# A change to a kernel

A Trainium2 kernel in Tile. Each change is traced through the code before it is run; then its result is given, and at the end why.

## The inputs

From the reference program:

~~~python
D_MODEL = 1024
BATCH = 1
SEQ = 256
DEPTH = 1
D_MIX = D_MODEL
ATT_WIDTH = D_MIX // 2
POOL_WIDTH = D_MIX - ATT_WIDTH
HEAD_DIM = 64
N_HEADS = ATT_WIDTH // HEAD_DIM
IDX_HEADS = 4
IDX_DIM = 64
IDX_ROPE_DIM = 32
INDEX_TOPK = 256
POOL_WINDOWS = (2, 4, 8, 16)
N_POOL_GROUPS = len(POOL_WINDOWS)
POOL_CH = POOL_WIDTH // N_POOL_GROUPS
D_FF = 2816
ROPE_THETA = 10000.0
NORM_EPS = 1e-6
Q_BLOCK = 128
IN_SPLITS = (ATT_WIDTH, ATT_WIDTH, ATT_WIDTH, IDX_HEADS * IDX_DIM, IDX_DIM, IDX_HEADS, POOL_WIDTH)
IN_COLS = sum(IN_SPLITS)
CHUNK = 128
A_WIDTH = D_MODEL
A_HEADS = 8
A_HEAD_DIM = A_WIDTH // A_HEADS
B_WIDTH = D_MODEL
B_GROUPS = 16
B_GROUP_DIM = B_WIDTH // B_GROUPS
CONV_WIDTH = 3
D_FF_2 = ((8 * D_MODEL // 3 + 127) // 128) * 128
N_IN = 2 * A_WIDTH + 3 * B_WIDTH + 2 * D_MODEL
EPS = 1e-6
_drawn_inputs = setup_inputs
def setup_inputs(seed=0):
    out = dict(first_inputs(seed))
    for name, value in second_inputs(seed + 1).items():
        if name != "x":
            out[name + "_2"] = value
    return out
def setup_inputs(seed=0):
    import zlib
    import numpy as np
    out = dict(_drawn_inputs(seed))
    spreads = {}
    factors = {'ffn1_norm': 2.995,
     'q_norm': 8.0,
     'k_norm': 8.0,
     'ffn2_norm': 6.077,
     'sgu_norm_2': 36.528,
     'sgu_b_2': 33.128,
     'ffn2_norm_2': 29.32,
     'pool_scale': 3.932,
     'ffn1_norm_2': 8.0,
     'mix_norm_2': 4.77}
    for name, (base, spread) in spreads.items():
        noise = np.random.default_rng([zlib.crc32(name.encode()), seed]).standard_normal(out[name].shape)
        drawn = base * np.exp(spread * noise) if base else spread * noise
        out[name] = __import__('jax').numpy.asarray(drawn.astype(out[name].dtype))
    for name, factor in factors.items():
        out[name] = (out[name] * factor).astype(out[name].dtype)
    return out
~~~

## The kernel

This version passes the check below.

~~~python
from contextlib import ExitStack, contextmanager
import numpy as np
import concourse.bacc as bacc
import concourse.bass as bass
import concourse.tile as tile
from concourse import mybir
from concourse.bass_utils import run_bass_kernel_spmd
F32 = mybir.dt.float32
F32R = mybir.dt.float32r
AF = mybir.ActivationFunctionType
ALU = mybir.AluOpType
AX = mybir.AxisListType
PSUM = bass.MemoryType.PSUM
P = 128
T = 256
D = 1024
KD = D // P
FF = 2816
KF = FF // P
HD = 64
NH = 8
EPS = 1e-6
NORMS = ("ffn1_norm", "mix_norm", "ffn2_norm", "ffn1_norm_2", "mix_norm_2", "ffn2_norm_2", "final_norm_2")
WINDOWS = (2, 4, 8, 16)
TOPK = 64
NEG = -3.0e38
TAKEN = -3.3e38
TAKEN_EDGE = -3.2e38
MASKED = -1.0e30
WARM = 14
ORDER = (
    ((2, 2, 0, 1, 0, 0, 1, 0, 0, 1, 0, 0, 1), (("s", 1), ("p", 2), ("p", 5))),
    ((0, 1, 0, 0, 1, 0, 0, 1, 0, 0, 1), (("s", 3), ("p", 4))),
)
class Block:
    def __init__(self, ctx, tc, a, out):
        self.tc, self.nc, self.a, self.out = tc, tc.nc, a, out
        pool = lambda name, bufs, **k: ctx.enter_context(tc.tile_pool(name=name, bufs=bufs, **k))
        self.const = pool("const", 1)
        self.raw = pool("raw", 2)
        self.wsp = pool("wsp", 3)
        self.big = pool("big", 1)
        self.work = pool("work", 2)
        self.small = pool("small", 4)
        self.psum = pool("psum", 1, space=PSUM)
        self.banks = 0
        self.turn = self.spare = False
        self.late = []
    def bank(self, tag, shape=(P, 512)):
        return self.psum.tile(list(shape), F32, tag=tag, name=tag, bufs=4)
    def ps(self, shape=(P, 512)):
        self.banks += 1
        return self.bank("acc" if self.banks % 8 < 4 else "tmp", shape)
    def weights(self, src):
        self.turn = not self.turn and self.spare
        raw = self.block() if self.turn else self.raw.tile([P, 2048], F32, tag="raw", name="raw")
        raw = raw[:, : src.shape[1]]
        self.nc.sync.dma_start(raw, src)
        return self.parts(raw)
    def parts(self, raw):
        hi = self.wsp.tile([P, 2048], F32R, tag="whi", name="whi")[:, : raw.shape[1]]
        lo = self.wsp.tile([P, 2048], F32R, tag="wlo", name="wlo")[:, : raw.shape[1]]
        self.split(hi, lo, raw)
        return hi, lo
    def split(self, hi, lo, x):
        self.nc.scalar.activation(hi, x, AF.Copy)
        self.nc.vector.tensor_tensor(lo, x, hi.bitcast(F32), op=ALU.subtract)
    def mm3(self, ps, a, b, start, stop):
        mm = self.nc.tensor.matmul
        mm(ps, lhsT=a[0], rhs=b[0], start=start, stop=False)
        mm(ps, lhsT=a[0], rhs=b[1], start=False, stop=False)
        mm(ps, lhsT=a[1], rhs=b[0], start=False, stop=stop)
    def both(self, x):
        return x[:, 0, :], x[:, 1, :]
    def mm(self, ps, a, b, start=True, stop=True):
        self.nc.tensor.matmul(ps, lhsT=a, rhs=b, start=start, stop=stop)
    def rsqrt(self, out, in_, scale):
        n = in_.shape[1]
        v = self.small.tile([P, 32], F32, tag="var", name="var")[:, :n]
        self.nc.vector.tensor_scalar(v, in_, scale, EPS, op0=ALU.mult, op1=ALU.add)
        self.nc.gpsimd.tensor_tensor(out, v, self.mhalf[:, :n], op=ALU.pow)
    @contextmanager
    def stage(self, blocks, spare=False):
        with self.tc.tile_pool(name="blocks", bufs=blocks) as self.blocks:
            self.spare = spare
            yield
            self.turn = self.spare = False
    def flush(self, passed=99):
        late, self.late = self.late, []
        for n, f in late:
            if n > passed:
                self.late.append((n - passed, f))
            else:
                f()
    def later(self, f, n=1):
        self.late.append((n, f))
    def rows(self, accs, w, x, k0, nk, last, n=512, tiles=(0, 1)):
        for t in tiles:
            for k in range(k0, k0 + nk):
                s = slice((k - k0) * n, (k - k0) * n + n)
                self.mm3(accs[t][:, :n], self.both(x[:, k, :, t * P : t * P + P]), (w[0][:, s], w[1][:, s]), k == 0, k == last)
    def token_major(self, accs, src, n, c):
        self.rows(accs, self.weights(src[c]), self.hT, 4 * c, 4, KD - 1, n)
    def combined(self, dst, x):
        tt = self.nc.vector.tensor_tensor
        whole = self.block().rearrange("p (k t) -> p k t", t=T)
        tt(whole, x[:, :, 0, :].bitcast(F32), x[:, :, 1, :].bitcast(F32), op=ALU.add)
        (x11, x21), (x12, x22) = [[whole[:, 4 * c : 4 * c + 4, t * P : t * P + P] for t in range(2)] for c in range(2)]
        s = self.block().rearrange("p (k t) -> p k t", t=P)
        s1, s2, s3, s4 = [s[:, 4 * i : 4 * i + 4, :] for i in range(4)]
        tt(s1, x21, x22, op=ALU.subtract)
        tt(s2, x11, s1, op=ALU.subtract)
        tt(s3, x21, x11, op=ALU.subtract)
        tt(s4, x12, s2, op=ALU.subtract)
        self.split(dst[:, :, 0, :], dst[:, :, 1, :], s)
    def block(self, src=None):
        b = self.blocks.tile([P, 2048], F32, tag="block", name="block")
        if src is not None:
            self.nc.sync.dma_start(b, src)
        return b
    def quad(self, pool, b, x, xc):
        nc, tt = self.nc, self.nc.vector.tensor_tensor
        of_x = lambda c, t: lambda k: self.both(x[:, 4 * c + k, :, t * P : t * P + P])
        of_xc = lambda i: lambda k: self.both(xc[:, 4 * i + k, :, :])
        def product(left, w):
            ps = self.bank("tmp")
            for k in range(4):
                c = slice(k * 512, k * 512 + 512)
                self.mm3(ps, left(k), (w[0][:, c], w[1][:, c]), k == 0, k == 3)
            return ps
        p = lambda tag: pool.tile([P, 512], F32, tag=tag, name=tag)
        def copy(ps, tag):
            y = p(tag)
            nc.scalar.activation(y, ps, AF.Copy)
            return y
        more = lambda w, src: nc.gpsimd.dma_start(w, src, accum_op=ALU.add)
        (b11, b12), (b21, b22) = b
        w11, w12, w22, w21 = self.block(b11), self.block(b12), self.block(b22), self.block(b21)
        more(w12, b22)
        y11 = copy(product(of_x(0, 0), self.parts(w11)), "p1")
        more(w11, b12)
        yield
        p7 = copy(product(of_xc(2), self.parts(w12)), "p7")
        yield
        y12 = copy(product(of_xc(3), self.parts(w22)), "p3")
        yield
        y21 = p("p2")
        tt(y21, product(of_x(1, 0), self.parts(w21)), y11, op=ALU.add)
        y11, v = y21, y11
        yield
        p5 = copy(product(of_xc(0), self.parts(w11)), "p5")
        yield
        tt(w11, w11, w22, op=ALU.add)
        tt(v, product(of_xc(1), self.parts(w11)), v, op=ALU.subtract)
        tt(p7, p7, v, op=ALU.add)
        tt(v, v, p5, op=ALU.add)
        tt(p5, p7, p5, op=ALU.add)
        tt(y12, y12, v, op=ALU.add)
        yield
        tt(w11, w11, w21, op=ALU.add)
        tt(p7, product(of_x(1, 1), self.parts(w11)), p7, op=ALU.subtract)
        return [y11, p7], [y12, p5]
    def turned(self, dst, x, k):
        for t in range(2):
            n = x[t].shape[1] // P
            pt = self.bank("tmp", (P, 4, P))
            for i in range(n):
                self.nc.tensor.transpose(pt[:, i, :], x[t][:, i * P : i * P + P], self.ident)
            s = slice(t * P, t * P + P)
            self.split(dst[:, k : k + n, 0, s], dst[:, k : k + n, 1, s], pt[:, :n, :])
    def gain(self, norm, k):
        return self.gains[:, NORMS.index(norm) * KD + k :][:, :1]
    def feed(self, k, x, norm):
        g = self.gain(norm, k)
        hi, lo = self.both(self.hT[:, k, :, :])
        self.nc.scalar.activation(hi, x, AF.Copy, scale=g)
        self.nc.vector.scalar_tensor_tensor(lo, x, g, hi.bitcast(F32), op0=ALU.mult, op1=ALU.subtract)
    def squares(self, t, f):
        if f == 0:
            self.sq = self.small.tile([P, 2, 2], F32, tag="sq", name="sq") if t == 0 else self.sq
        junk = self.work.tile([P, 512], F32, tag="junk", name="junk", bufs=1)
        self.nc.scalar.activation(junk, self.X[t][:, f * 512 : f * 512 + 512], AF.Square, accum_out=self.sq[:, f, t : t + 1])
    def rstd(self):
        tot = self.small.tile([P, 2], F32, tag="tot", name="tot")
        self.nc.vector.tensor_tensor(tot, self.sq[:, 0, :], self.sq[:, 1, :], op=ALU.add)
        r = self.small.tile([P, 2], F32, tag="rstd", name="rstd")
        self.rsqrt(r, tot, 1.0 / D)
        return r
    def row(self, r):
        pr = self.ps()
        for t in range(2):
            dg = self.m2.tile([P, P], F32, tag="dg", name="dg", bufs=2)
            self.nc.vector.tensor_scalar(dg, self.ident, r[:, t : t + 1], None, op0=ALU.mult)
            self.mm(pr[:, t * P : t * P + P], self.ones, dg)
        R = self.m2.tile([P, T], F32, tag="R", name="R", bufs=2)
        self.nc.scalar.activation(R, pr[:, :T], AF.Copy)
        return R
    def add(self, accs, f, scale, following, tiles=(0, 1)):
        nc = self.nc
        s = slice(f * 512, f * 512 + 512)
        for t in tiles:
            x = self.X[t][:, s]
            nc.vector.scalar_tensor_tensor(x, accs[t], scale, x, op0=ALU.mult, op1=ALU.add)
        if following is None:
            return
        for t in tiles:
            self.squares(t, f)
        if following == "final_norm_2":
            return
        if f == 0:
            self.hT = self.big.tile([P, KD, 2, T], F32R, tag="hT", name="hT")
        def pair(k):
            pt = self.bank("tmp", (P, 2, T))
            for i in range(2):
                for t in range(2):
                    nc.tensor.transpose(pt[:, i, t * P : t * P + P], self.X[t][:, (k + i) * P : (k + i) * P + P], self.ident)
            for i in range(2):
                self.feed(k + i, pt[:, i, :], following)
        for k in (4 * f, 4 * f + 2):
            self.later(lambda k=k: pair(k))
    def warm_up(self):
        ps = self.bank("tmp")
        for _ in range(WARM):
            self.mm(ps[:, :P], self.ones, self.ones)
    def cold_start(self, accs, src):
        nc, a = self.nc, self.a
        self.hT = self.big.tile([P, KD, 2, T], F32R, tag="hT", name="hT")
        for c in range(2):
            w = []
            for i in range(2):
                raw = self.block()
                hi = self.wsp.tile([P, 2048], F32R, tag="whi", name="whi")
                lo = self.wsp.tile([P, 2048], F32R, tag="wlo", name="wlo")
                w.append((raw, hi, lo))
            for i, k in [(i, k) for k in range(4) for i in range(2)] if c == 0 else [(i, k) for i in range(2) for k in range(4)]:
                kd, s = 4 * c + k, slice(k * 512, k * 512 + 512)
                raw, hi, lo = w[i]
                if i == 0 and k % 2 == 0:
                    xT = self.work.tile([P, 2, T], F32, tag="pr", name="xT", bufs=4)
                    nc.sync.dma_start(xT, a["xT"][:, kd : kd + 2, :])
                (nc.scalar if kd + i == 0 else nc.sync).dma_start(raw[:, s], src[i, c][:, s])
                if kd + i == 0:
                    first = self.small.tile([P, 1], F32, tag="tot1", name="first")
                    nc.scalar.activation(first, self.ones[:, :1], AF.Silu)
                if i == 0:
                    self.feed(kd, xT[:, k % 2, :], "ffn1_norm")
                self.split(hi[:, s], lo[:, s], raw[:, s])
                for t in range(2):
                    self.mm3(accs[i][t], self.both(self.hT[:, kd, :, t * P : t * P + P]), (hi[:, s], lo[:, s]), kd == 0, kd == KD - 1)
                if c == 1 and i == 0 and k == 3:
                    nc.sync.dma_start(self.ident, a["ident"])
                    for t in range(2):
                        nc.sync.dma_start(self.X[t], a["x"][t])
        for t in range(2):
            for f in range(2):
                self.squares(t, f)
    def ffn(self, n, following, first=False):
        nc, a = self.nc, self.a
        gu, d, d_end = a[f"gu{n}"], a[f"d{n}"], a[f"de{n}"]
        with self.stage(4), self.tc.tile_pool(name="act", bufs=1) as pool:
            act = pool.tile([P, KF, 2, T], F32R, tag="act", name="act")
            xc = pool.tile([P, 16, 2, P], F32R, tag="xc", name="xc")
            r = None
            def gated(j, gs, us):
                prs = []
                for t in range(2):
                    w = gs[t].shape[1]
                    sg = self.work.tile([P, 512], F32, tag="sg", name="sg")[:, :w]
                    nc.scalar.activation(sg, gs[t], AF.Silu, scale=r[:, t : t + 1])
                    pr = self.work.tile([P, 512], F32, tag="pr", name="pr", bufs=4)[:, :w]
                    nc.vector.scalar_tensor_tensor(pr, us[t], r[:, t : t + 1], sg, op0=ALU.mult, op1=ALU.mult)
                    prs.append(pr)
                self.later(lambda: self.turned(act, prs, 4 * j), 2)
            two = lambda: [self.bank("acc") for _ in range(2)]
            def plain(j):
                G = two()
                self.token_major(G, gu[2 * j], 512, 0)
                yield
                self.token_major(G, gu[2 * j], 512, 1)
                if j < 5:
                    yield
                    U = two()
                    self.token_major(U, gu[2 * j + 1], 512, 0)
                    yield
                    self.token_major(U, gu[2 * j + 1], 512, 1)
                    gated(j, G, U)
                else:
                    gated(j, [x[:, :T] for x in G], [x[:, T:] for x in G])
            def seven(j):
                gated(j, *(yield from self.quad(pool, [[gu[2 * j + i, c] for i in range(2)] for c in range(2)], self.hT, xc)))
            G, U = two(), two()
            if first:
                self.cold_start((G, U), gu)
            else:
                self.token_major(G, gu[0], 512, 0)
                self.flush()
                self.token_major(U, gu[1], 512, 0)
                self.flush()
                self.token_major(G, gu[0], 512, 1)
            r = self.rstd()
            if not first:
                self.token_major(U, gu[1], 512, 1)
            gated(0, G, U)
            for order, blocks in ORDER:
                steps = [seven(j) if kind == "s" else plain(j) for kind, j in blocks]
                for n, i in enumerate(order):
                    next(steps[i], None)
                    if n == 0 and order is ORDER[0][0]:
                        self.combined(xc, self.hT)
                    self.flush(2 - (blocks[i][0] == "s"))
            down = lambda f, c: self.weights(d[f, c] if c < 5 else d_end[f])
            for f in range(2):
                accs = two()
                split = f == 1 and following == "final_norm_2"
                for c in range(4 if split else 6):
                    self.rows(accs, down(f, c), act, 4 * c, 4 if c < 5 else 2, KF - 1)
                    self.flush(2)
                if split:
                    ws = [down(f, c) for c in (4, 5)]
                    for t in range(2):
                        for c in (4, 5):
                            self.rows(accs, ws[c - 4], act, 4 * c, 4 if c < 5 else 2, KF - 1, tiles=[t])
                        self.add(accs, f, 0.5, following, [t])
                else:
                    self.add(accs, f, 0.5, following)
    def rope(self, dst, src, C, S, heads, half):
        nc = self.nc
        t1 = self.m1.tile([P, heads, 2 * half], F32, tag="rope1", name="rope1", bufs=2)
        nc.vector.tensor_tensor(t1, src, C[:, None, :].to_broadcast([P, heads, 2 * half]), op=ALU.mult)
        t2 = self.m1.tile([P, heads, 2 * half], F32, tag="rope2", name="rope2", bufs=2)
        for i in range(2):
            o, s = slice(i * half, i * half + half), slice(half - i * half, 2 * half - i * half)
            nc.vector.tensor_tensor(t2[:, :, o], src[:, :, s], S[:, None, o].to_broadcast([P, heads, half]), op=ALU.mult)
        nc.vector.tensor_tensor(dst, t1, t2, op=ALU.add)
    def mixer1_tables(self):
        nc, a, c1 = self.nc, self.a, self.c1
        load = lambda name, shape, engine=None: self.load(c1, name, shape, engine)
        self.cosi, self.sini = load("cosi", [P, 2, 32]), load("sini", [P, 2, 32])
        cosq, sinq = load("cosq", [P, 2, 64]), load("sinq", [P, 2, 64])
        self.causal, self.ncausal = load("causal", [P, 2, T], nc.gpsimd), load("ncausal", [P, 2, T], nc.gpsimd)
        self.band, self.pw = load("band", [P, 4, 384], nc.gpsimd), load("pool_w", [P, 4, P], nc.gpsimd)
        self.pscale = load("pool_scale", [P, 4], nc.gpsimd)
        self.tabs = {}
        for n in ("q", "k"):
            g = c1.tile([P, HD], F32, tag=f"{n}g", name=f"{n}g")
            nc.sync.dma_start(g, a[f"{n}_norm"].to_broadcast([P, HD]))
            C = c1.tile([P, 2, HD], F32, tag=f"{n}C", name=f"{n}C")
            S = c1.tile([P, 2, HD], F32, tag=f"{n}S", name=f"{n}S")
            nc.vector.tensor_tensor(C, cosq, g[:, None, :].to_broadcast([P, 2, HD]), op=ALU.mult)
            for i in range(2):
                o, s = slice(i * 32, i * 32 + 32), slice(32 - i * 32, 64 - i * 32)
                nc.vector.tensor_tensor(S[:, :, o], sinq[:, :, o], g[:, None, s].to_broadcast([P, 2, 32]), op=ALU.mult)
            self.tabs[n] = (C, S)
    def mixer1(self, following):
        nc, a = self.nc, self.a
        NI = 324
        order = [0, 2, 4, 6, 1, 3, 5, 7]
        accs = {}
        def products(name, c, n=512):
            if c == 0:
                accs[name] = [self.ps() for _ in range(2)]
            self.token_major(accs[name], a[f"w_{name}"], n, c)
        products("idx", 0, NI)
        self.flush()
        products("q", 0)
        products("idx", 1, NI)
        rt = self.rstd()
        self.mixer1_tables()
        rr = self.small.tile([P, 2], F32, tag="rr", name="rr")
        nc.vector.tensor_tensor(rr, rt, rt, op=ALU.mult)
        nc.vector.tensor_scalar(rr, rr, 1.0 / HD, None, op0=ALU.mult)
        qiT, wi = [], []
        kiT = self.m1.tile([P, T], F32, tag="kiT", name="kiT")
        for t in range(2):
            r, pi = rt[:, t : t + 1], accs["idx"][t]
            R = self.m1.tile([P, NH, HD], F32, tag="ro", name="R", bufs=2)
            nc.scalar.activation(R[:, 0:5, :], pi[:, 0:320].rearrange("p (h d) -> p h d", d=HD), AF.Copy, scale=r)
            w = self.m1.tile([P, 4], F32, tag="wi", name="wi", bufs=2)
            nc.vector.tensor_scalar(w, pi[:, 320:324], r, 0.5 * HD ** -0.5, op0=ALU.mult, op1=ALU.mult)
            wi.append(w)
            self.rope(R[:, 0:5, 0:32], R[:, 0:5, 0:32], self.cosi[:, t, :], self.sini[:, t, :], 5, 16)
            nc.vector.tensor_copy(R[:, 5, :], R[:, 4, :])
            pt = self.ps((P, 3, P))
            for i in range(3):
                nc.tensor.transpose(pt[:, i, :], R[:, 2 * i : 2 * i + 2, :].rearrange("p h d -> p (h d)"), self.ident)
            qT = self.m1.tile([P, 2, P], F32, tag="qiT", name="qiT", bufs=2)
            nc.scalar.activation(qT, pt[:, 0:2, :], AF.Copy)
            nc.scalar.activation(kiT[:, t * P : t * P + P], pt[:, 2, :], AF.Copy)
            qiT.append(qT)
        products("q", 1)
        left = []
        for t in range(2):
            n = P * (t + 1)
            acc = self.m1.tile([P, T], F32, tag="score", name="score", bufs=2)[:, :n]
            for h in range(4):
                s = slice((h % 2) * HD, (h % 2) * HD + HD)
                pr = self.ps()
                self.mm(pr[:, :n], qiT[t][s, h // 2, :], kiT[s, :n])
                rel = self.m1.tile([P, T], F32, tag="rel", name="rel", bufs=2)[:, :n]
                nc.scalar.activation(rel, pr[:, :n], AF.Relu)
                if h == 0:
                    nc.scalar.activation(acc, rel, AF.Copy, scale=wi[t][:, 0:1])
                else:
                    nc.vector.scalar_tensor_tensor(acc, rel, wi[t][:, h : h + 1], acc, op0=ALU.mult, op1=ALU.add)
            nc.vector.tensor_tensor(acc, acc, self.causal[:, t, :n], op=ALU.min)
            left.append(acc)
        def take(t, rounds):
            for _ in range(rounds):
                m8 = self.small.tile([P, 8], F32, tag="m8", name="m8")
                nc.vector.max(m8, left[t])
                new = self.m1.tile([P, T], F32, tag=f"left{t}", name="left", bufs=2)[:, : left[t].shape[1]]
                nc.vector.match_replace(new, m8, left[t], TAKEN)
                left[t] = new
        rounds = TOPK // 8
        take(0, rounds)
        products("k", 0)
        take(1, rounds // 2)
        def heads(n):
            rs, ros = [], []
            for t in range(2):
                src = accs[n][t].rearrange("p (h d) -> p h d", d=HD)
                ss = self.small.tile([P, NH], F32, tag="ss8", name="ss8")
                for h in range(NH):
                    sq = self.m1.tile([P, HD], F32, tag="sqh", name="sqh", bufs=2)
                    nc.scalar.activation(sq, src[:, h, :], AF.Square, accum_out=ss[:, h : h + 1])
                r = self.small.tile([P, NH], F32, tag=f"r8{n}", name="r8")
                self.rsqrt(r, ss, rr[:, t : t + 1])
                ro = self.m1.tile([P, NH, HD], F32, tag="ro", name="ro", bufs=2)
                self.rope(ro, src, self.tabs[n][0][:, t, :], self.tabs[n][1][:, t, :], NH, 32)
                nc.vector.tensor_scalar(r, r, rt[:, t : t + 1], HD ** -0.5 if n == "q" else 1.0, op0=ALU.mult, op1=ALU.mult)
                if n == "k":
                    for h in range(NH):
                        nc.scalar.activation(ro[:, h, :], ro[:, h, :], AF.Copy, scale=r[:, h : h + 1])
                rs.append(r)
                ros.append(ro)
            return rs, ros
        qk = self.m1.tile([P, 2, 4, T], F32, tag="qk", name="qk")
        def turn(n, ros):
            dT = qk[:, n == "k", :, :]
            for t in range(2):
                pt = self.ps((P, 4, P))
                for i in range(4):
                    nc.tensor.transpose(pt[:, i, :], ros[t][:, 2 * i : 2 * i + 2, :].rearrange("p h d -> p (h d)"), self.ident)
                nc.scalar.activation(dT[:, :, t * P : t * P + P], pt, AF.Copy)
            return dT
        rq, ros = heads("q")
        products("k", 1)
        take(1, rounds - rounds // 2)
        bias = []
        for t in range(2):
            n = P * (t + 1)
            b = self.m1.tile([P, T], F32, tag="bias", name="bias", bufs=2)[:, :n]
            nc.vector.scalar_tensor_tensor(b, left[t], TAKEN_EDGE, self.ncausal[:, t, :n], op0=ALU.is_gt, op1=ALU.max)
            nc.vector.tensor_scalar(b, b, MASKED, None, op0=ALU.mult)
            bias.append(b)
        qT = turn("q", ros)
        def values(n):
            v = self.m1.tile([P, 2, 512], F32, tag=f"{n}s", name=f"{n}s")
            for t in range(2):
                if n == "v":
                    nc.scalar.activation(v[:, t, :], accs[n][t], AF.Copy, scale=rt[:, t : t + 1])
                else:
                    nc.vector.tensor_scalar(v[:, t, :], accs[n][t], rt[:, t : t + 1], None, op0=ALU.mult)
            return v
        _, ros = heads("k")
        products("v", 0)
        products("v", 1)
        kT = turn("k", ros)
        V = values("v")
        products("u", 0)
        Es, sums = [], []
        for t in range(2):
            n = P * (t + 1)
            per = 512 // n
            L = self.m1.tile([P, NH, n], F32, tag=f"L{t}", name="L")
            mx = self.small.tile([P, NH], F32, tag="mx", name="mx")
            for h0 in range(0, NH, per):
                pl = self.ps((P, per, n))
                for i in range(per):
                    h = order[h0 + i]
                    s = slice((h % 2) * HD, (h % 2) * HD + HD)
                    self.mm(pl[:, i, :], qT[s, h // 2, t * P : t * P + P], kT[s, h // 2, :n])
                for i in range(per):
                    nc.vector.tensor_tensor_reduce(L[:, h0 + i, :], pl[:, i, :], bias[t], 1.0, NEG, ALU.add, ALU.max, mx[:, h0 + i : h0 + i + 1])
            for i in range(2):
                m = mx[:, 4 * i : 4 * i + 4]
                nc.vector.scalar_tensor_tensor(m, m, -1.0, rq[t][:, i::2], op0=ALU.mult, op1=ALU.mult)
            sm = self.small.tile([P, NH], F32, tag="sm", name="sm")
            for h in range(NH):
                nc.scalar.activation(L[:, h, :], L[:, h, :], AF.Exp, bias=mx[:, h : h + 1],
                                     scale=rq[t][:, order[h] : order[h] + 1], accum_out=sm[:, h : h + 1])
            Es.append(L)
            sums.append(sm)
        products("u", 1)
        U = values("u")
        mT = [None, self.m1.tile([P, 4, 2, T], F32R, tag="qk", name="mT")]
        def means():
            pls = []
            for i in range(2):
                pp = self.ps((P, 2, T))
                for j in range(2):
                    g = 2 * i + j
                    c = slice(g * P, g * P + P)
                    self.mm(pp[:, j, :], U[:, 0, c], self.band[:, g, 0:T], True, False)
                    self.mm(pp[:, j, P:T], U[:, 1, c], self.band[:, g, T : T + P], False, True)
                pl = self.m1.tile([P, 2, T], F32, tag="pl", name="pl", bufs=2)
                nc.scalar.activation(pl, pp, AF.Copy)
                pls.append(pl)
            return pls
        def pooled(pls):
            for g in range(4):
                p2 = self.ps()
                self.mm(p2[:, :T], self.pw[:, g, :], pls[g // 2][:, g % 2, :])
                hi, lo = self.both(mT[1][:, g, :, :])
                scale = self.pscale[:, g : g + 1]
                nc.scalar.activation(hi, p2[:, :T], AF.Copy, scale=scale)
                nc.vector.scalar_tensor_tensor(lo, p2[:, :T], scale, hi.bitcast(F32), op0=ALU.mult, op1=ALU.subtract)
        def project(half, f):
            accs = [self.ps() for _ in range(2)]
            w = self.weights(a["w_out"][2 * half + f])
            for t in range(2):
                self.rows(accs, w, mT[half], 0, 4, 3, tiles=[t])
                self.flush()
            self.add(accs, f, 1.0, None if half else following)
        ETs = self.big.tile([P, 3 * NH, P], F32, tag="hT", name="ETs")
        def turned(t):
            E = Es[t]
            ET = ETs[:, 8 * t : 16 + 8 * t, :]
            blocks = [(h, b) for h in range(NH) for b in range(t + 1)]
            for i0 in range(0, len(blocks), 4):
                pt = self.ps((P, 4, P))
                for i in range(4):
                    h, b = blocks[i0 + i]
                    nc.tensor.transpose(pt[:, i, :], E[:, h, b * P : b * P + P], self.ident)
                if i0 % 8:
                    nc.vector.tensor_copy(ET[:, i0 : i0 + 4, :], pt)
                else:
                    nc.scalar.activation(ET[:, i0 : i0 + 4, :], pt, AF.Copy)
            return ET
        def attend(t, ET):
            rc = self.small.tile([P, 4, 2], F32, tag="rc", name="rc")
            nc.vector.reciprocal(rc.rearrange("p i j -> p j i"), sums[t].rearrange("p (j i) -> p j i", i=4))
            rc = rc.rearrange("p i j -> p (i j)")
            po = self.ps((P, NH, HD))
            for h in range(NH):
                hd = order[h]
                for b in range(t + 1):
                    self.mm(po[:, hd, :], ET[:, h * (t + 1) + b, :], V[:, b, hd * HD : hd * HD + HD], b == 0, b == t)
            O = self.m1.tile([P, NH, HD], F32, tag="ro", name="O", bufs=2)
            nc.vector.tensor_tensor(O, po, rc[:, :, None].to_broadcast([P, NH, HD]), op=ALU.mult)
            return O
        def out(t, O):
            pt = self.ps((P, 4, P))
            for i in range(4):
                nc.tensor.transpose(pt[:, i, :], O[:, 2 * i : 2 * i + 2, :].rearrange("p h d -> p (h d)"), self.ident)
            s = slice(t * P, t * P + P)
            self.split(mT[0][:, :, 0, s], mT[0][:, :, 1, s], pt)
        ET = turned(0)
        pls = means()
        O = attend(0, ET)
        pooled(pls)
        ET = turned(1)
        mT[0] = self.m1.tile([P, 4, 2, T], F32R, tag="L1", name="mT")
        project(1, 0)
        out(0, O)
        O = attend(1, ET)
        project(1, 1)
        out(1, O)
        project(0, 0)
        project(0, 1)
    def mixer2_tables(self):
        load = lambda name, shape: self.load(self.c2, name, shape, self.nc.gpsimd)
        self.sw, self.sb, self.cw = load("sgu_w", [P, 8, P]), load("sgu_b", [P, 8]), load("conv_w", [P, 8, 3])
        self.sn = self.c2.tile([P, D], F32, tag="sn", name="sn")
        self.nc.gpsimd.dma_start(self.sn, self.a["sgu_norm"].to_broadcast([P, D]))
    def mixer2(self, following):
        nc, a, m2 = self.nc, self.a, self.m2
        def halves(name, f, accs, x, flush=False):
            for c in range(2):
                self.rows(accs, self.weights(a[name][f, c]), x, 4 * c, 4, KD - 1)
                if flush and c == 0:
                    self.flush()
        gv = m2.tile([P, 2, D], F32, tag="gv", name="gv")
        pv = [[self.ps() for _ in range(2)] for _ in range(2)]
        for f in range(2):
            self.rows(pv[f], self.weights(a["w_v2"][f, 0]), self.hT, 0, 4, KD - 1)
            self.flush()
        for f in range(2):
            self.rows(pv[f], self.weights(a["w_v2"][f, 1]), self.hT, 4, 4, KD - 1)
            if f == 0:
                rt = self.rstd()
                self.mixer2_tables()
                sw, sn, cw, sb = self.sw, self.sn, self.cw, self.sb
            for t in range(2):
                nc.scalar.activation(gv[:, t, f * 512 : f * 512 + 512], pv[f][t], AF.Gelu_apprx_tanh, scale=rt[:, t : t + 1])
        for t in range(2):
            ss = self.small.tile([P, 2], F32, tag="ss", name="ss")
            for f in range(2):
                junk = self.work.tile([P, 512], F32, tag="junk", name="junk", bufs=1)
                nc.scalar.activation(junk, gv[:, t, f * 512 : f * 512 + 512], AF.Square, accum_out=ss[:, f : f + 1])
            tot = self.small.tile([P, 1], F32, tag="tot1", name="tot")
            nc.vector.tensor_tensor(tot, ss[:, 0:1], ss[:, 1:2], op=ALU.add)
            r = self.small.tile([P, 1], F32, tag="r1", name="r1")
            self.rsqrt(r, tot, 1.0 / D)
            nc.vector.scalar_tensor_tensor(gv[:, t, :], gv[:, t, :], r, sn, op0=ALU.mult, op1=ALU.mult)
        R = self.row(rt)
        R2 = m2.tile([P, T], F32, tag="R2", name="R2")
        nc.vector.tensor_tensor(R2, R, R, op=ALU.mult)
        def scaled(ps, by):
            x = self.m2.tile([P, T], F32, tag="gn", name="gn", bufs=2)
            nc.vector.tensor_tensor(x, ps[:, :T], by, op=ALU.mult)
            return x
        def column(w, i):
            ps = self.ps()
            for k in range(KD):
                s = slice(i * D + k * P, i * D + k * P + P)
                self.mm3(ps[:, :T], (w[0][:, s], w[1][:, s]), self.both(self.hT[:, k, :, :]), k == 0, k == KD - 1)
            return ps
        yb = m2.tile([P, KD, 2, T], F32R, tag="yb", name="yb")
        for j in range(KD):
            w = self.weights(a["w_cx"][j])
            if j % 2 == 0:
                wb = self.weights(a["w_b2"][j // 2])
            gc = scaled(column(w, 0), R2)
            px = column(w, 1)
            tt = m2.tile([P, T + 2], F32, tag="tt", name="tt", bufs=2)
            nc.gpsimd.memset(tt[:, 0 : T + 2 : T + 1], 0.0)
            nc.vector.tensor_tensor(tt[:, 1 : T + 1], px[:, :T], gc, op=ALU.mult)
            cv = m2.tile([P, T], F32, tag="cv", name="cv", bufs=2)
            nc.vector.tensor_scalar(cv, tt[:, 0:T], cw[:, j, 0:1], None, op0=ALU.mult)
            for i in (1, 2):
                nc.vector.scalar_tensor_tensor(cv, tt[:, i : i + T], cw[:, j, i : i + 1], cv, op0=ALU.mult, op1=ALU.add)
            pb = column(wb, j % 2)
            z = m2.tile([P, T], F32, tag="zb", name="z", bufs=2)
            nc.vector.tensor_tensor(z, scaled(pb, R), cv, op=ALU.mult)
            self.split(yb[:, j, 0, :], yb[:, j, 1, :], z)
        ya = m2.tile([P, KD, 2, T], F32R, tag="ya", name="ya")
        def spatial(f):
            pu = [self.ps() for _ in range(2)]
            halves("w_u2", f, pu, self.hT, flush=True)
            zs = []
            for t in range(2):
                u = self.work.tile([P, 512], F32, tag="sg", name="u")
                nc.scalar.activation(u, pu[t], AF.Gelu_apprx_tanh, scale=rt[:, t : t + 1])
                pg = self.ps((P, 4, P))
                for i in range(4):
                    self.mm(pg[:, i, :], sw[:, 4 * f + i, :], gv[:, t, (4 * f + i) * P : (4 * f + i) * P + P])
                z = self.work.tile([P, 512], F32, tag="pr", name="z", bufs=4)
                for i in range(4):
                    s = slice(i * P, i * P + P)
                    nc.vector.scalar_tensor_tensor(z[:, s], pg[:, i, :], sb[:, 4 * f + i : 4 * f + i + 1], u[:, s], op0=ALU.add, op1=ALU.mult)
                zs.append(z)
            self.later(lambda: self.turned(ya, zs, 4 * f))
        spatial(0)
        spatial(1)
        mT = [m2.tile([P, 4, 2, T], F32R, tag=tag, name="mT") for tag in ("gv", "mT")]
        for f in range(2):
            parts = []
            for name, proj, y in (("w_gb2", "w_pb2", yb), ("w_ga2", "w_pa2", ya)):
                pg = [self.ps() for _ in range(2)]
                halves(name, f, pg, self.hT, flush=True)
                ss = []
                for t in range(2):
                    s = m2.tile([P, 512], F32, tag="s", name="s", bufs=3)
                    nc.scalar.activation(s, pg[t], AF.Sigmoid, scale=rt[:, t : t + 1])
                    ss.append(s)
                py = [self.ps() for _ in range(2)]
                halves(proj, f, py, y)
                for t in range(2):
                    m = self.work.tile([P, 512], F32, tag="pr", name="m", bufs=4)
                    nc.vector.tensor_tensor(m, py[t], ss[t], op=ALU.mult)
                    parts.append(m)
            for t in range(2):
                nc.vector.tensor_tensor(parts[t], parts[t], parts[2 + t], op=ALU.add)
            self.later(lambda parts=parts, f=f: self.turned(mT[f], parts[:2], 0))
        accs = [[self.ps() for _ in range(2)] for _ in range(2)]
        for f in range(2):
            for c in range(2):
                w = self.weights(a["w_out_2"][f, c])
                for t in range(2):
                    for k in range(4):
                        c4 = slice(k * 512, k * 512 + 512)
                        self.mm3(accs[f][t], self.both(mT[c][:, k, :, t * P : t * P + P]), (w[0][:, c4], w[1][:, c4]),
                                 k + c == 0, k + 4 * c == KD - 1)
                if c == 0:
                    self.flush()
            self.add(accs[f], f, 1.0, following)
    def load(self, pool, name, shape, engine=None):
        t = pool.tile(shape, F32, tag=name, name=name)
        (engine or self.nc.sync).dma_start(t, self.a[name])
        return t
    def run(self):
        nc, a, tc = self.nc, self.a, self.tc
        self.ones = self.const.tile([P, P], F32, name="ones")
        nc.gpsimd.memset(self.ones, 1.0)
        self.mhalf = self.const.tile([P, 32], F32, name="mhalf")
        nc.gpsimd.memset(self.mhalf, -0.5)
        self.X = [self.const.tile([P, D], F32, name=f"X{t}") for t in range(2)]
        self.gains = self.load(self.const, "gains", [P, len(NORMS) * KD], nc.scalar)
        self.ident = self.const.tile([P, P], F32, name="ident")
        self.warm_up()
        self.ffn(1, "mix_norm", first=True)
        with self.stage(2, True), tc.tile_pool(name="c1", bufs=1) as self.c1, tc.tile_pool(name="m1", bufs=1) as self.m1:
            self.mixer1("ffn2_norm")
        self.ffn(2, "ffn1_norm_2")
        self.ffn(3, "mix_norm_2")
        with self.stage(2, True), tc.tile_pool(name="c2", bufs=1) as self.c2, tc.tile_pool(name="m2", bufs=1) as self.m2:
            self.mixer2("ffn2_norm_2")
        self.ffn(4, "final_norm_2")
        fg = self.raw.tile([P, 2048], F32, tag="raw", name="fg")[:, :D]
        nc.sync.dma_start(fg, a["final"].to_broadcast([P, D]))
        for t in range(2):
            y = self.raw.tile([P, 2048], F32, tag="raw", name="y")[:, :D]
            tot = self.small.tile([P, 1], F32, tag="tot1", name="tot")
            nc.vector.tensor_tensor(tot, self.sq[:, 0, t : t + 1], self.sq[:, 1, t : t + 1], op=ALU.add)
            r = self.small.tile([P, 1], F32, tag="r1", name="r1")
            self.rsqrt(r, tot, 1.0 / D)
            for f in range(2):
                s = slice(f * 512, f * 512 + 512)
                nc.vector.tensor_tensor(y[:, s], self.X[t][:, s], fg[:, s], op=ALU.mult)
            for f in range(2):
                s = slice(f * 512, f * 512 + 512)
                if f:
                    nc.vector.tensor_scalar(y[:, s], y[:, s], r, None, op0=ALU.mult)
                else:
                    nc.scalar.activation(y[:, s], y[:, s], AF.Copy, scale=r)
                (nc.scalar if f == 0 and t == 1 else nc.sync).dma_start(self.out[t * P : t * P + P, s], y[:, s])
def _constants():
    pos = np.arange(T, dtype=np.float32)
    def tables(half):
        inv = np.float32(10000.0) ** (-np.arange(half, dtype=np.float32) / np.float32(half))
        ang = pos[:, None] * inv[None, :].astype(np.float32)
        c, s = np.cos(ang).astype(np.float32), np.sin(ang).astype(np.float32)
        rows = lambda z: np.ascontiguousarray(z.reshape(2, P, 2 * half).transpose(1, 0, 2))
        return rows(np.concatenate([c, c], 1)), rows(np.concatenate([-s, s], 1))
    out = {"ident": np.eye(P, dtype=np.float32)}
    out["cosi"], out["sini"] = tables(16)
    out["cosq"], out["sinq"] = tables(32)
    seen = (np.arange(T)[None, :] <= np.arange(T)[:, None]).reshape(2, P, T).transpose(1, 0, 2)
    out["causal"] = np.where(seen, np.float32(-NEG), np.float32(NEG)).astype(np.float32)
    out["ncausal"] = np.where(seen, 0.0, 1.0).astype(np.float32)
    s, t = np.arange(T)[:, None], np.arange(T)[None, :]
    band = np.zeros((4, T, T), np.float32)
    for g, w in enumerate(WINDOWS):
        inside = (s <= t) & (s > t - w)
        band[g] = np.where(inside, np.float32(1.0) / np.minimum(t + 1, w).astype(np.float32), 0.0) - (s == t)
    out["band"] = np.concatenate([band[:, :P, :], band[:, P:, P:]], 2).transpose(1, 0, 2)
    return {k: np.ascontiguousarray(v, dtype=np.float32) for k, v in out.items()}
def _by_tile(*ws):
    parts = [w.reshape(KD, P, -1, P).transpose(2, 1, 0, 3) for w in ws]
    return np.stack(parts, 2).reshape(parts[0].shape[0], P, -1)
def _by_rows(w, k):
    return w.reshape(-1, k, P, w.shape[1]).transpose(0, 2, 1, 3).reshape(-1, P, k * w.shape[1])
def _chunks(w):
    return np.stack([_by_rows(w[:, i : i + 512], 4) for i in range(0, w.shape[1], 512)])
def _gate_up(g, u):
    cols = [m[:, i : i + 512] for i in range(0, FF - T, 512) for m in (g, u)]
    return _chunks(np.concatenate([*cols, g[:, FF - T :], u[:, FF - T :]], 1))
def _layout(i):
    i = {k: np.asarray(v) for k, v in i.items()}
    one = {k: (v[0] if k not in ("x", "final_norm_2") else v) for k, v in i.items()}
    out = {"x": i["x"][0].reshape(2, P, D), "xT": i["x"][0].T.reshape(KD, P, T).transpose(1, 0, 2)}
    downs = [one["ffn1_w_down"], one["ffn2_w_down"], one["ffn1_w_out_2"], one["ffn2_w_out_2"]]
    gates = [(one[f"ffn{s}_w_gate"], one[f"ffn{s}_w_up"]) for s in "12"]
    gates += [(w[:, :FF], w[:, FF:]) for w in (one["ffn1_w_in_2"], one["ffn2_w_in_2"])]
    for n, (gu, w) in enumerate(zip(gates, downs), 1):
        out[f"gu{n}"] = _gate_up(*gu)
        out[f"d{n}"] = _chunks(w[: 20 * P])
        out[f"de{n}"] = np.stack([_by_rows(w[20 * P :, f * 512 : f * 512 + 512], 2)[0] for f in range(2)])
    w = one["w_in"]
    q, k, v, qi, ki, wi, u = np.split(w, np.cumsum([512, 512, 512, 256, 64, 4]), axis=1)
    out["w_idx"] = _by_rows(np.concatenate([qi, ki, wi], 1), 4)
    for n, m in (("q", q), ("k", k), ("v", v), ("u", u)):
        out[f"w_{n}"] = _by_rows(m, 4)
    out["w_out"] = np.concatenate([_chunks(one["w_out"][:512])[:, 0], _chunks(one["w_out"][512:])[:, 0]])
    out["pool_w"] = one["pool_w"].transpose(1, 0, 2)
    out["pool_scale"] = one["pool_scale"].reshape(4, P).T
    w = one["w_in_2"]
    u, v, gb, gc, xb, ga, gbb = np.split(w, 7, axis=1)
    for n, m in (("w_v2", v), ("w_u2", u), ("w_ga2", ga), ("w_gb2", gbb), ("w_pa2", one["w_proj_a_2"]),
                 ("w_pb2", one["w_proj_b_2"]), ("w_out_2", one["w_out_2"])):
        out[n] = _chunks(m)
    out["w_b2"] = _by_tile(gb).reshape(4, 2, P, D).transpose(0, 2, 1, 3).reshape(4, P, 2 * D)
    out["w_cx"] = _by_tile(gc, xb)
    out["sgu_w"] = one["sgu_w_2"].transpose(2, 0, 1)
    out["sgu_norm"] = one["sgu_norm_2"].reshape(1, D)
    out["sgu_b"] = one["sgu_b_2"].T
    out["conv_w"] = one["conv_w_2"].reshape(3, 8, P).transpose(2, 1, 0)
    out["final"] = one["final_norm_2"].reshape(1, D)
    out["gains"] = np.concatenate([one[n].reshape(KD, P).T for n in NORMS], 1)
    for n in ("q_norm", "k_norm"):
        out[n] = one[n].reshape(1, HD)
    return {k: np.ascontiguousarray(v) for k, v in out.items()}
def kernel(**inputs):
    arrays = {**_layout(inputs), **_constants()}
    nc = bacc.Bacc("TRN2", target_bir_lowering=False, num_devices=1)
    a = {n: nc.dram_tensor(f"in_{n}", v.shape, F32, kind="ExternalInput").ap() for n, v in arrays.items()}
    out = nc.dram_tensor("out", (T, D), F32, kind="ExternalOutput").ap()
    with tile.TileContext(nc) as tc, ExitStack() as ctx:
        Block(ctx, tc, a, out).run()
    r = run_bass_kernel_spmd(nc, [{f"in_{n}": v for n, v in arrays.items()}], core_ids=[0])
    return r.results[0]["out"].reshape(1, T, D)
~~~

## The check

Each version is built for the chip and then run in the instruction-level simulator with its race detector on. The run must end, and the outputs must be finite and agree with the reference within bounds. A version can fail by a data race, a semaphore race, a deadlock, NaN or inf, wrong values, a read of memory that it has not written, or a refusal by the build. The simulator fills memory that was never written with NaN and refuses most reads of bytes that still belong to an earlier tile. Tile gives a tile its slot at its first write; tiles of one tag take their slots in the order in which the code first writes them, while other ready work may be reordered; a deadlock over slots is found when the kernel is built. The race detector takes semaphore waits and drains, with what follows from them, as order. Queue order serves between TensorE's matmuls and transposes, except in the row-tile case below; on another engine it does not order a compute instruction's write after an earlier compute instruction's read, whatever the distance. It also counts as data races, when nothing orders them, two engines on one PSUM bank and 32-partition quadrant, reads included; two matmuls from different row tiles of one tiling mode into one bank and quadrant; and two Pool instructions in which different Q7 cores both read or both write the same 16 partitions, the cores being counted from each operand's start partition. A wait on an engine's compute instruction covers its earlier compute instructions. Most reads of SBUF or PSUM bytes last written under another tensor's name are refused, padding included.

## Change 1, to the kernel above

~~~diff
--- before.py
+++ after.py
@@ -28,10 +28,7 @@
 TAKEN_EDGE = -3.2e38
 MASKED = -1.0e30
 WARM = 14
-ORDER = (
-    ((2, 2, 0, 1, 0, 0, 1, 0, 0, 1, 0, 0, 1), (("s", 1), ("p", 2), ("p", 5))),
-    ((0, 1, 0, 0, 1, 0, 0, 1, 0, 0, 1), (("s", 3), ("p", 4))),
-)
+ORDER = "eaeaa2a2aa2a244bb4bb4bdbdbdddddddddd"
 class Block:
     def __init__(self, ctx, tc, a, out):
         self.tc, self.nc, self.a, self.out = tc, tc.nc, a, out
@@ -47,10 +44,10 @@
         self.turn = self.spare = False
         self.late = []
     def bank(self, tag, shape=(P, 512)):
-        return self.psum.tile(list(shape), F32, tag=tag, name=tag, bufs=4)
+        return self.psum.tile(list(shape), F32, tag=tag, name=tag, bufs={"acc": 5, "tmp": 3}[tag])
     def ps(self, shape=(P, 512)):
         self.banks += 1
-        return self.bank("acc" if self.banks % 8 < 4 else "tmp", shape)
+        return self.bank("acc" if self.banks % 8 < 5 else "tmp", shape)
     def weights(self, src):
         self.turn = not self.turn and self.spare
         raw = self.block() if self.turn else self.raw.tile([P, 2048], F32, tag="raw", name="raw")
@@ -112,11 +109,12 @@
         tt(s2, x11, s1, op=ALU.subtract)
         tt(s3, x21, x11, op=ALU.subtract)
         tt(s4, x12, s2, op=ALU.subtract)
+        yield
         self.split(dst[:, :, 0, :], dst[:, :, 1, :], s)
     def block(self, src=None):
         b = self.blocks.tile([P, 2048], F32, tag="block", name="block")
         if src is not None:
-            self.nc.sync.dma_start(b, src)
+            self.nc.gpsimd.dma_start(b, src)
         return b
     def quad(self, pool, b, x, xc):
         nc, tt = self.nc, self.nc.vector.tensor_tensor
@@ -152,14 +150,15 @@
         yield
         tt(w11, w11, w22, op=ALU.add)
         tt(v, product(of_xc(1), self.parts(w11)), v, op=ALU.subtract)
+        yield
+        tt(w11, w11, w21, op=ALU.add)
+        w = self.parts(w11)
+        ps = product(of_x(1, 1), w)
         tt(p7, p7, v, op=ALU.add)
         tt(v, v, p5, op=ALU.add)
         tt(p5, p7, p5, op=ALU.add)
-        tt(y12, y12, v, op=ALU.add)
-        yield
-        tt(w11, w11, w21, op=ALU.add)
-        tt(p7, product(of_x(1, 1), self.parts(w11)), p7, op=ALU.subtract)
-        return [y11, p7], [y12, p5]
+        tt(p7, ps, p7, op=ALU.subtract)
+        return y11, p7, y12, v, p5
     def turned(self, dst, x, k):
         for t in range(2):
             n = x[t].shape[1] // P
@@ -261,33 +260,59 @@
             act = pool.tile([P, KF, 2, T], F32R, tag="act", name="act")
             xc = pool.tile([P, 16, 2, P], F32R, tag="xc", name="xc")
             r = None
-            def gated(j, gs, us):
+            def silu(gs):
+                sgs = []
+                for t in range(2):
+                    sg = self.work.tile([P, 512], F32, tag="sg", name="sg")[:, : gs[t].shape[1]]
+                    nc.scalar.activation(sg, gs[t], AF.Silu, scale=r[:, t : t + 1])
+                    sgs.append(sg)
+                return sgs
+            def gated(j, sgs, us):
                 prs = []
                 for t in range(2):
-                    w = gs[t].shape[1]
-                    sg = self.work.tile([P, 512], F32, tag="sg", name="sg")[:, :w]
-                    nc.scalar.activation(sg, gs[t], AF.Silu, scale=r[:, t : t + 1])
-                    pr = self.work.tile([P, 512], F32, tag="pr", name="pr", bufs=4)[:, :w]
-                    nc.vector.scalar_tensor_tensor(pr, us[t], r[:, t : t + 1], sg, op0=ALU.mult, op1=ALU.mult)
+                    pr = self.work.tile([P, 512], F32, tag="pr", name="pr", bufs=4)[:, : us[t].shape[1]]
+                    nc.vector.scalar_tensor_tensor(pr, us[t], r[:, t : t + 1], sgs[t], op0=ALU.mult, op1=ALU.mult)
                     prs.append(pr)
                 self.later(lambda: self.turned(act, prs, 4 * j), 2)
             two = lambda: [self.bank("acc") for _ in range(2)]
-            def plain(j):
+            def eight(j):
                 G = two()
                 self.token_major(G, gu[2 * j], 512, 0)
                 yield
                 self.token_major(G, gu[2 * j], 512, 1)
+                sgs = silu([x[:, :T] for x in G] if j == 5 else G)
                 if j < 5:
                     yield
                     U = two()
                     self.token_major(U, gu[2 * j + 1], 512, 0)
                     yield
                     self.token_major(U, gu[2 * j + 1], 512, 1)
-                    gated(j, G, U)
-                else:
-                    gated(j, [x[:, :T] for x in G], [x[:, T:] for x in G])
+                gated(j, sgs, [x[:, T:] for x in G] if j == 5 else U)
             def seven(j):
-                gated(j, *(yield from self.quad(pool, [[gu[2 * j + i, c] for i in range(2)] for c in range(2)], self.hT, xc)))
+                y11, y21, y12, x, y22 = yield from self.quad(pool, [[gu[2 * j + i, c] for i in range(2)] for c in range(2)], self.hT, xc)
+                def rest():
+                    tt = nc.vector.tensor_tensor
+                    tt(y12, y12, x, op=ALU.add)
+                    gated(j, silu([y11, y21]), [y12, y22])
+                self.later(rest, 3)
+            def down():
+                for f in range(2):
+                    accs = two()
+                    w = lambda c: self.weights(d[f, c] if c < 5 else d_end[f])
+                    rows = lambda c, w, last, **k: self.rows(accs, w, act, 4 * c, 4 if c < 5 else 2, last, **k)
+                    split = f == 1 and following == "final_norm_2"
+                    order = (0, 1, 2, 4, 5, 3) if f == 0 else range(4 if split else 6)
+                    for c in order:
+                        rows(c, w(c), 15 if f == 0 else KF - 1)
+                        yield
+                    if split:
+                        ws = [w(4), w(5)]
+                        for t in range(2):
+                            for c in (4, 5):
+                                rows(c, ws[c - 4], KF - 1, tiles=[t])
+                            self.add(accs, f, 0.5, following, [t])
+                    else:
+                        self.add(accs, f, 0.5, following)
             G, U = two(), two()
             if first:
                 self.cold_start((G, U), gu)
@@ -300,29 +325,14 @@
             r = self.rstd()
             if not first:
                 self.token_major(U, gu[1], 512, 1)
-            gated(0, G, U)
-            for order, blocks in ORDER:
-                steps = [seven(j) if kind == "s" else plain(j) for kind, j in blocks]
-                for n, i in enumerate(order):
-                    next(steps[i], None)
-                    if n == 0 and order is ORDER[0][0]:
-                        self.combined(xc, self.hT)
-                    self.flush(2 - (blocks[i][0] == "s"))
-            down = lambda f, c: self.weights(d[f, c] if c < 5 else d_end[f])
-            for f in range(2):
-                accs = two()
-                split = f == 1 and following == "final_norm_2"
-                for c in range(4 if split else 6):
-                    self.rows(accs, down(f, c), act, 4 * c, 4 if c < 5 else 2, KF - 1)
-                    self.flush(2)
-                if split:
-                    ws = [down(f, c) for c in (4, 5)]
-                    for t in range(2):
-                        for c in (4, 5):
-                            self.rows(accs, ws[c - 4], act, 4 * c, 4 if c < 5 else 2, KF - 1, tiles=[t])
-                        self.add(accs, f, 0.5, following, [t])
-                else:
-                    self.add(accs, f, 0.5, following)
+            gated(0, silu(G), U)
+            combined = self.combined(xc, self.hT)
+            next(combined)
+            steps = {"a": seven(1), "b": seven(3), "2": eight(2), "4": eight(4), "e": eight(5), "d": down()}
+            for step in ORDER:
+                next(steps[step], None)
+                self.flush(1 if step in "ab" else 2)
+                next(combined, None)
     def rope(self, dst, src, C, S, heads, half):
         nc = self.nc
         t1 = self.m1.tile([P, heads, 2 * half], F32, tag="rope1", name="rope1", bufs=2)
~~~

### Trace

1. Hunks in the diff's order.
- `ORDER` becomes a string of step letters and drives the generators of `ffn`.
- `bank`, `ps`: PSUM tags acc/tmp go from 4/4 to 5/3 banks; `ps` gives acc for `banks % 8 < 5`.
- `combined`: a `yield` before the split into `xc`; touches tag "block".
- `block`: weight loads move from the sync queue to the gpsimd queue.
- `quad`: the last additions on p7, v, p5 move behind product seven; the `y12 += v` goes to the caller.
- `silu`, `gated`, `eight`, `seven`, `down`: tags sg (2 slots), pr (4), acc; `down` becomes a generator with chunk order (0,1,2,4,5,3) for f=0.
- The driver loop: one `next` per letter, `flush(1 or 2)`, `next(combined, None)`.

2. The string by position: 1 e, 2 a, 3 e, 4 a, 5 a, 6 "2", 7 a, 8 "2", 9 a, 10 a, 11 "2", 12 a, 13 "2", 14 "4", 15 "4", 16 b, 17 b, 18 "4", 19 b, 20 b, 21 "4", 22 b, 23 d, 24 b, 25 d, 26 b, then ten d at 27 to 36. Totals: e 2, a 7, b 7, "2" 4, "4" 4, d 12. A generator with n yields needs n+1 calls to run its tail. `quad` has six yields, so seven calls suffice. `eight(j<5)` has three yields and gets four calls; `eight(5)` has one and gets two.

3. Does `down` finish? For f=0, `for c in order: rows(...); yield` takes calls 1 to 6. Call 7 issues `self.add(accs, 0, ...)`, then f=1, c=0. Calls 8 to 12 issue c=1 to 5, and call 12 stops at the `yield` after c=5. `self.add(accs, f, 0.5, following)` for f=1 needs call 13, which the string does not hold. In `ffn(4)`, `range(4)` makes 10 yields and call 11 runs the split tail, so only that one is complete. In ffn 1, 2 and 3 the second `add` is never traced.

4. What goes with the missing `add(accs, 1, ...)`: the update of `X[t][:, 512:1024]`, `squares(t, 1)`, and `pair(4)`, `pair(6)`. The f=0 call does run `self.hT = self.big.tile(...)` and, through `squares(0, 0)`, a fresh `self.sq`. Its pairs run in the flush of step 31 and write `hT[:, 0:4]`. In `mixer1`, `products("idx", 0)` reads k=0..3, which are written. `self.flush()` finds `late` empty. `products("idx", 1, NI)` calls `rows(..., self.hT, 4, 4, ...)` and reads `hT[:, 4:8]`. The pool `big` has one slot, so these bytes are what `cold_start` fed into the earlier hT tile. `rstd` reads `self.sq[:, 1, :]`, also never written under the new tile. Both are reads the simulator refuses, on every schedule.

5. Could the build stop earlier over PSUM slots in `ffn`? G and U hold four of five acc banks. Step 1 wants two: one is free, the other comes when `silu(G)` has read G, which is issued before. Later holdings are G5 over steps 1–3, G2 6–8, U2 11–13, G4 14–15, U4 18–21, down f=0 23–31, down f=1 31–36; at most four are live. Each tmp tile of `product`, `turned` and `pair` is read within its own step. The unread f=1 accumulators have their matmuls as last accessors, so nothing waits on a reader.

6. PSUM in the mixers, with tmp at counts 5, 6, 7 mod 8. `mixer1`: idx 1,2 and q 3,4 are acc; k is 15 (tmp) and 16; v 19,20; u 23 (tmp) and 24. The last `project` takes 53, 54, both tmp; its flush runs `pair` after the first write of 53 and before that of 54, so two tmp banks are open to the pairs. `mixer2`: pv is 55 (tmp), 56, 57, 58. The final `accs` are 108 (acc), 109, 110, 111 (tmp). Slots come at the first write: 109 is live with `turned` using the other two, is read by `add` for f=0, then 110 and 111 are live with one bank left for the pairs. No cycle forms.

7. Tag sg, two slots, now held across steps. `silu` of block 2 is at step 8 and is read by `gated(2)` at step 13. `later(rest, 3)` at step 12 drops to 2 in `flush(1)` and runs in the flush of step 13, after `gated(2)`. Block 4 holds sg over steps 15–21; `rest` of block 3 is queued at step 26 and runs at step 27. The pairs never overlap. Tag pr holds at most the two of block 2 and the two of block 1 at step 13, four of four.

8. Is `act` written before `down` reads it? `turned` runs for j=0 at step 1, j=5 at 3, j=2 at 13, j=1 at 14, j=4 at 21, j=3 in the flush of step 28. The reads are c=0 at 23, c=1 at 25, c=2 at 27, c=4 at 28, c=5 (k=20, 21) at 29 and c=3 (k=12..15) at 30. Each follows its writer. `start` is k==0, the first chunk; `stop` is `last` = 15, the last k of c=3.

9. Tags block and p1..p7. `combined` takes two of four blocks; the split of `s` is traced after step 1, before `quad` asks for four at step 2 and before `xc` is first read at step 4. Its inputs are only hT, so w22 and w21 get their slots without depending on later Pool work; the `pow` of `rstd` is traced earlier. `rest` of block 1 (step 13) precedes the first p1 write of block 3 (step 16).

10. Arithmetic in `quad`. The sequence `v = ps - v`, `p7 += v`, `v += p5`, `p5 = p7 + p5`, `p7 = ps - p7` is the old one. `y12 += v` reads v after `v += p5` and nothing writes v afterwards, so the value is unchanged. The returned order maps y11 and p7 to the gate, y12 and p5 to the up half, as before.

11. The gpsimd load is a plain float32 copy from DRAM to SBUF, 128 partitions by 8 KiB, legal for the software descriptor path. `more(w12, b22)` accumulates onto the same bytes; the Trainium skill, "DMA: Bandwidth & Descriptors", states that sharing a queue does not order two DMAs, and the order here rests on Tile's tracked dependency on tile w12, which yields a wait on the load's semaphore.

12. Weighing. Steps 5 to 11 close, so the build should succeed and the first feed-forward block should run cleanly to its end. The certain fault is step 3: twelve d letters where thirteen are needed. Its first effects are the reads in step 4, of `sq[:, 1, :]` in `rstd` and of `hT[:, 4:8]` in `products("idx", 1)`, whichever is scheduled first. Wrong values from the missing residual update, or NaN from an untouched `sq` slot, rank behind, since the refused read comes before any output. The forecast is a failure at the start of `mixer1` by a read of memory not written under the current tile.

Verdict before the run: it reads memory that it has not written, or goes out of bounds (chance of passing: 7 in 100).

### Result

The version read memory that it had not written, or went out of bounds.

~~~text
RuntimeError: Attempt to read data for sbuf tensor sq_1226 (id: 160) accessed memory that's uninitialized
~~~

## Trying a fix

Step 3 found it: twelve d letters where thirteen are needed. Step 4 names this read: sq_1226 is likely the fresh `self.sq` of the f=0 add in the first `ffn`, whose `sq[:, 1, :]` `rstd` reads. Number 160 is only its id. One more d runs the second add.

~~~diff
--- before.py
+++ after.py
@@ -29,5 +29,5 @@
 MASKED = -1.0e30
 WARM = 14
-ORDER = "eaeaa2a2aa2a244bb4bb4bdbdbdddddddddd"
+ORDER = "eaeaa2a2aa2a244bb4bb4bdbdbddddddddddd"
 class Block:
     def __init__(self, ctx, tc, a, out):
~~~

The thirteenth call resumes `down` after f=1, c=5 and issues the second `add`: residual, both `squares(t, 1)` and, in that step's flush, pairs 4 and 6, which complete `hT`. Three tmp banks serve these pairs, and the acc banks gain their reader. In `ffn(4)` the extra `next` meets an exhausted generator and does nothing. What remains is a race or a late read in code that the first stop hid, such as the mixers with five and three banks. Chance of passing: 84 in 100.

The patched version passed the check.

The pass confirms that the missing thirteenth call was the fault that stopped the run, and that the simulator found no other one behind it. The patched version was not run on a chip. The patch cures the fault and keeps the whole change. The f=1 pairs of the first three blocks now run in the last step's flush instead of in the next block, which no run compared. No other schedule string needs mending.

## Why change 1 failed

Code after the last `yield` of a generator runs only on one call more than there are yields, and `next(steps[step], None)` reports neither a short count nor a surplus one. Before the change, a plain `for f in range(2)` loop in `ffn` reached both `add` calls, so no count of letters could drop one.

A chip would be harmed too (not run): the code drops the residual update of 512 columns in three feed-forward blocks.

The trace in hindsight. Steps 3 and 4 decided it, and both hold. The result settles which read came first: the one of `sq`, not that of `hT[:, 4:8]`; this second read, of bytes written only under the earlier `hT` tile, has the same cause and is gone in the patched version. The pass of the patched version supports steps 5 to 11 in the simulator. Step 11 rested on Tile's tracked dependency for `more(w12, b22)`, builder behaviour not printed in the kernel.

To carry over. When a loop body becomes a generator driven by `next(..., None)` from a schedule string, count the calls per generator: code after the last `yield` needs one call more than there are yields, and a short count drops it silently. Then list what that tail writes and who reads it.
